# A change to a kernel

A Trainium2 kernel in raw Bass. Each change is traced through the code before it is run; then its result is given, and at the end why.

## The inputs

From the reference program:

~~~python
D_MODEL = 1024
BATCH = 1
SEQ = 256
DEPTH = 2
DEC_BATCH = 1
DEC_SEQ = 64
PAST_LEN = 512
CHUNK = 64
EPS = 1e-6
NEG_INF = -1e30
POOL_WINDOWS = (2, 4, 8, 16)
POOL_GROUPS = 4
POOL_GROUP_DIM = D_MODEL // 8
POOL_WIDTH = POOL_GROUPS * POOL_GROUP_DIM
POOL_HIST = 16 - 1
SWA_HEADS = 8
SWA_KV_HEADS = 2
SWA_HEAD_DIM = 64
SWA_GROUP = SWA_HEADS // SWA_KV_HEADS
SWA_WIDTH = SWA_HEADS * SWA_HEAD_DIM
SWA_KV_WIDTH = SWA_KV_HEADS * SWA_HEAD_DIM
WINDOW = 128
WINDOW_CHUNKS = WINDOW // CHUNK
BAND = WINDOW + CHUNK
NUM_BUCKETS = 32
MAX_DISTANCE = 128
MLA_HEADS = 8
MLA_NOPE_DIM = 64
MLA_ROPE_DIM = 32
MLA_QK_DIM = MLA_NOPE_DIM + MLA_ROPE_DIM
MLA_V_DIM = 64
MLA_Q_LORA = 384
MLA_KV_LORA = 256
MLA_WIDTH = MLA_HEADS * MLA_V_DIM
ROPE_THETA = 10000.0
Q_BLOCK = 128
N_BRANCH = 3
D_FF = -(-8 * D_MODEL // (3 * 256)) * 256
OFF_SWA_Q = POOL_WIDTH
OFF_SWA_K = OFF_SWA_Q + SWA_WIDTH
OFF_SWA_V = OFF_SWA_K + SWA_KV_WIDTH
OFF_MLA_Q = OFF_SWA_V + SWA_KV_WIDTH
~~~

The reference program's inputs, by name, type and shape:

~~~text
x_prompt: float32 [1, 256, 1024]
x_sample: float32 [1, 64, 1024]
cache_mla_latent: float32 [2, 1, 512, 256]
cache_mla_krope: float32 [2, 1, 512, 32]
cache_swa_k: float32 [2, 1, 128, 2, 64]
cache_swa_v: float32 [2, 1, 128, 2, 64]
state_pool: float32 [2, 1, 15, 512]
rel_bias: float32 [32, 8]
norm_mix: float32 [2, 1024]
w_in: float32 [2, 1024, 5024]
pool_w: float32 [2, 4, 128, 128]
pool_scale: float32 [2, 512]
swa_q_norm: float32 [2, 64]
swa_k_norm: float32 [2, 64]
swa_sink: float32 [2, 8]
mla_q_norm: float32 [2, 384]
mla_w_qup: float32 [2, 384, 768]
mla_kv_norm: float32 [2, 256]
mla_w_kvup: float32 [2, 256, 1024]
mla_qk_q_norm: float32 [2, 96]
mla_qk_k_norm: float32 [2, 96]
w_branch_pool: float32 [2, 512, 1024]
w_branch_swa: float32 [2, 512, 1024]
w_branch_mla: float32 [2, 512, 1024]
w_out: float32 [2, 1024, 1024]
norm_ffn: float32 [2, 1024]
w_gate_up: float32 [2, 1024, 5632]
w_down: float32 [2, 2816, 1024]
~~~

## The kernel

This version passes the check below. Parts that the changes do not touch are left out, as marked.

~~~python
import math
from contextlib import ExitStack
import concourse.bass as bass
import numpy as np
from concourse import mybir
F32 = mybir.dt.float32
F32R = mybir.dt.float32r
ALU = mybir.AluOpType
ACT = mybir.ActivationFunctionType
AX = mybir.AxisListType
ds = bass.ds
DEPTH, D, SEQ, DEC, PAST = 2, 1024, 256, 64, 512
T = SEQ + DEC
KC = D // 128
DFF = 2816
FC = DFF // 128
EPS = 1e-6
CHUNK, WINDOW, BAND = 64, 128, 192
MH, QK, NOPE, ROPE = 8, 96, 64, 32
ROWS = NOPE + 2 * ROPE
NKEY = SEQ + DEC + PAST
KP = NKEY // 2
SK = (DEC + PAST) // 2
KB = -(-NKEY // 128)
POOLS = (2, 4, 8, 16)
HIST = 15
FULLW = HIST + SEQ + HIST + DEC
MSCALE = 1.0 / math.sqrt(QK)
U_KVK, U_KVV, U_KV, U_KR, U_QL, U_POOL, U_SK, U_SV, U_SQ, U_PW, U_QUP, U_GATE, U_MERGE, U_OUT, U_FFN, U_DOWN = (
    0, 1, 2, 4, 5, 8, 12, 13, 14, 18, 19, 22, 46, 58, 66, 110)
NU = 132
RING = 4
LEAD = 3
EARLY = 6
WARM = 4
T_KV, T_KR, T_QL, T_POOL, T_SK, T_SV, T_SQ, T_TV, T_PY, T_Q, T_ATT, T_MERGE, T_FFN = (
    0, 2, 3, 6, 10, 11, 12, 16, 18, 22, 30, 71, 87)
NT = 131
QT = 6
ITEMS, SW_ITEMS = 9, 5
BR_GATES = 12
def gate_unit(g):
    return U_GATE + (g if g < BR_GATES else BR_GATES + 3 * (g - BR_GATES))
def branch_unit(b, r):
    return U_GATE + BR_GATES + 3 * r + 1 + b
def gate_tile(g):
    if g < BR_GATES:
        return T_ATT + g + (0 if g < 2 else (g - 2) // 2)
    return T_ATT + BR_GATES + SW_ITEMS + 6 * (g - BR_GATES)
def branch_tile(b, m):
    return T_ATT + BR_GATES + SW_ITEMS + 6 * (m // 2) + 1 + 2 * b + m % 2
def item_tile(i):
    return T_ATT + (4 + 3 * i if i < SW_ITEMS else BR_GATES + SW_ITEMS + 6 * (i - SW_ITEMS) + 5)
N_KV, N_Q, N_SWK, NNORM = 0, 1, 2, 3
NSTAT = NNORM + 2
C_MIX, C_FFN, C_PS, C_SWQ, C_SWK, C_MQ, C_MKV, C_GQ, C_GK, C_SINK, NPAR = 0, 8, 16, 20, 21, 22, 25, 27, 28, 29, 33
K_ONES, K_BLK, K_ID, K_COR, K_EPS, K_OWN, K_COS, K_SIN, NCST = 0, 128, 256, 384, 448, 450, 452, 772, 1092
CACHED = 4
KEY0 = (320, 448, 576, 704, 0, 128, 192)
VSLOT = (3, 4, 5, 6, 0, 1, 2)
HALF = 64
def fresh(kb):
    return slice(0 if kb < KB - 1 else HALF, 128)
def stored(u):
    l, r = divmod(u, NU)
    return l * NU + (r + 6 if r < 2 else r - 2 if r < 8 else r)
VBLK = (0, 64, 128, 256, 320)
PCHUNK = ((1, 256, 0), (0, 192, 640), (0, 0, 768), (1, 0, 1024))
TURNED = (0, 640, 768, 1024, 896, 1152)
SWA = [(0, 64, 0, 0, None), (0, 128, 0, 0, None), (0, 192, 0, 1, 0), (64, 192, 1, 2, 1), (256, 192, 3, 4, 2)]
class Signals:
    def __init__(self, sem):
# ... lines 73 to 95 left out
        self.tile_full = sem("tile_full")
        self.tile_free = sem("tile_free")
        self.stat_full = sem("stat_full")
        self.std_ready = sem("std_ready")
        self.stat_applied = sem("stat_applied")
# ... lines 101 to 126 left out
        self.sq_mq = sem("sq_mq")
# ... lines 128 to 130 left out
        self.ckv_cache_high = sem("ckv_cache_high")
        self.ckv_high = sem("ckv_high")
        self.ckv_ready = sem("ckv_ready")
        self.kr_ready = sem("kr_ready")
        self.win_ready = sem("win_ready")
        self.d_ready = sem("d_ready")
        self.d_high = sem("d_high")
        self.d_low = sem("d_low")
        self.cq_high = sem("cq_high")
        self.cq_ready = sem("cq_ready")
        self.kn_zero = sem("kn_zero")
        self.q_plain = sem("q_plain")
        self.q_pair = sem("q_pair")
        self.q_turned = sem("q_turned")
        self.hist_zero = sem("hist_zero")
        self.pad_rows = sem("pad_rows")
        self.s_full = sem("s_full")
        self.s_sub = sem("s_sub")
        self.p_ready = sem("p_ready")
        self.p_norm = sem("p_norm")
        self.pt_full = sem("pt_full")
        self.pt_copied = sem("pt_copied")
        self.pt_copied_act = sem("pt_copied_act")
        self.yp_high = sem("yp_high")
        self.ya_high = sem("ya_high")
# ... lines 156 to 174 left out
def trunk(nc, w_all, x_in, par_in, cst_in, rb_in, oh_in, lat_in, kr_in, swk_in, swv_in, hist_in,
          y_out, lat_out, kr_out, k_out, v_out, pool_out, scratch):
    base = [(nc.sbuf_base + 63) // 64 * 64]
    def at(name, shape, dt, offset):
        return nc.alloc_sbuf_tensor_at(name, shape, dt, offset=offset)
    def size(shape):
        return int(np.prod(shape[1:])) * 4
    def sb(name, shape, dt=F32):
        t = at(name, shape, dt, base[0])
        base[0] += (size(shape) + 31) // 32 * 32
        return t
    X = sb("X", [128, KC, T])
    AH = sb("AH", [128, KC, T], F32R)
    AL = sb("AL", [128, KC, T], F32R)
    raw = sb("raw", [128, RING, 1024])
    rW = base[0]
    WH = sb("WH", [128, RING, 1024], F32R)
    WF = at("WF", [128, KC, 64], F32, rW + U_KR % RING * 4096)
    WL = sb("WL", [128, RING, 1024], F32R)
    rstd = sb("rstd", [128, T])
    ssum = sb("ssum", [128, T])
# ... lines 196 to 202 left out
    sink2 = sb("sink2", [128, 4])
# ... lines 204 to 206 left out
    SQ = at("SQ", [128, 4, T], F32, r0)
# ... lines 208 to 211 left out
    V = sb("V", [128, 7, 512])
    rQ = base[0]
    Q = sb("Q", [ROWS, MH, T])
# ... lines 215 to 222 left out
    kT = sb("kT", [128, 448])
# ... lines 224 to 228 left out
    BH = at("BH", [128, KC, T], F32R, r1)
    BL = at("BL", [128, KC, T], F32R, r1 + KC * T * 4)
# ... lines 231 to 236 left out
    G = sb("G", [128, 16, T])
# ... lines 238 to 253 left out
    WKH = at("WKH", [128, 2, 1024], F32R, o)
    WKL = at("WKL", [128, 2, 1024], F32R, o + 8192)
    full = at("full", [128, 4, FULLW], F32, o)
    cqH = at("cqH", [128, 3, T], F32R, o + 4 * FULLW * 4)
    cqL = at("cqL", [128, 3, T], F32R, o + (4 * FULLW + 3 * T) * 4)
    vT = at("vT", [128, 448], F32, o + (4 * FULLW + 6 * T) * 4)
    assert (4 * FULLW + 6 * T + 448) * 4 <= 16384
    o += 16384
    krT = at("krT", [96, NKEY], F32, o)
    brel = at("brel", [8, 256], F32, o)
    o += NKEY * 4
    stdk = at("stdk", [128, 2, T], F32, o + 2 * KP * 4)
    sqm = at("sqm", [128, 4, T], F32, o)
    qr = at("qr", [128, 2, 2, T], F32, o)
    krn = at("krn", [128, KB, ROPE], F32, o)
    krs = at("krs", [128, KB, ROPE], F32, o + KB * ROPE * 4)
    ssq = at("ssq", [128, KB, MH], F32, o + 2 * KB * ROPE * 4)
    rk = at("rk", [128, KB, MH], F32, o + 2 * KB * ROPE * 4 + KB * MH * 4)
    krm = at("krm", [128, 2, KB], F32, o + 2 * KB * ROPE * 4 + 2 * KB * MH * 4)
    o += 2 * KP * 4 + 2 * T * 4
    assert o <= nc.sbuf_usable_end and base[0] <= nc.sbuf_usable_end, (o, base[0], nc.sbuf_usable_end)
    fa = at("fa", [128, 2, T], F32, r2)
    fb = at("fb", [128, 2, T], F32, r2 + 2 * T * 4)
    fth = at("fth", [128, 2, T], F32, r2 + 4 * T * 4)
    fab = at("fab", [128, 2, T], F32, r2 + 6 * T * 4)
    fp = at("fp", [128, 2, T], F32, r2 + 8 * T * 4)
    rb = at("rb", [32, 8], F32, rQ + 7 * T * 4)
    onehot = at("onehot", [32, 256], F32, rQ + 7 * T * 4 + 64)
    psum = nc.alloc_psum_tensor("psum", [128, 8, 512], F32)
    s = Signals(nc.alloc_semaphore)
    raw_ready = [nc.alloc_semaphore(f"raw_ready{i}") for i in range(RING)]
    DVE_STEPS, POOL_STEPS = 41, 11
    def tbank(t):
        return 4 + t % 4
    def kbank(kb):
        return 4 + 2 * (kb % 2)
    def sbank(idx):
        return (2, 2, 2, 3, 0)[idx]
    def home(u):
        r = u % NU
        return (WKH[:, r, :], WKL[:, r, :]) if r < U_KV else (WH[:, u % RING, :], WL[:, u % RING, :])
    def col(c, l, rows=slice(0, 128), n=1):
        return par[rows, ds(l * NPAR + c, n)]
    ones = cst[:, K_ONES:K_ONES + 128]
    blk = cst[:, K_BLK:K_BLK + 128]
    ident = cst[:, K_ID:K_ID + 128]
    cos, sin = cst[:, K_COS:K_COS + T], cst[:, K_SIN:K_SIN + T]
# ... lines 301 to 331 left out
    def even_bank(i):
        return 3 if i < SW_ITEMS - 1 else tbank(item_tile(i) + 1)
    def window_out(i, tp):
        b = tbank(item_tile(i))
        out = psum[:, b, tp * 128:tp * 128 + 128] if SWA[i][4] is None else psum[:, (even_bank(i), b)[tp], 0:128]
        return out.rearrange("p (h q) -> p h q", h=2)
# ... lines 338 to 400 left out
        def products(out, slot, c0, cols, high, low, first, last):
            mm(out, WH[:, slot, c0:c0 + cols], high, start=first, stop=False)
            mm(out, WH[:, slot, c0:c0 + cols], low, start=False, stop=False)
            return mm(out, WL[:, slot, c0:c0 + cols], high, start=False, stop=last)
        def open_tile(l, t):
            if t in (T_KR, T_QL):
                pe.wait_ge(s.v_ready if t % 2 else s.kn_ready, l * KB + CACHED)
            elif T_POOL <= t < T_POOL + 4:
                pe.wait_ge(s.v_ready if t % 2 else s.kn_ready, l * KB + KB - (1 if t < T_POOL + 2 else 0))
            elif t >= 4:
                pe.wait_ge(s.tile_free, l * NT + t - 3)
        def dense(l, u, t, between=None):
            open_tile(l, t)
            pe.wait_ge(s.split_ready, l * NU + u + 1)
            out = psum[:, tbank(t), 0:T]
            for k in range(KC):
                if k == KC // 2 and between is not None:
                    between()
                last = products(out, u % RING, k * 128, 128, AH[:, k, :], AL[:, k, :], k == 0, k == KC - 1)
            last.then_inc(s.tile_full, 1)
        def latent_sum(l):
            b = stat_bank(l, N_KV + 1)
            pe.wait_ge(s.sq_kv, l + 1)
            for m in range(2):
                last = mm(psum[:, b, 0:T], ones, SQ[:, m, :], start=m == 0, stop=m == 1)
            last.then_inc(s.stat_full, 1)
# ... lines 427 to 443 left out
        def stat_bank(l, idx):
            if idx >= 4:
                pe.wait_ge(s.std_ready, l * NSTAT + idx - 3)
            return sbank(idx)
        def stat_one(l, n, sem, value, mat, rows, sq, width):
            b = stat_bank(l, n + 1)
            pe.wait_ge(sem, value)
            mm(psum[0:rows, b, 0:width], mat, sq, start=True, stop=True).then_inc(s.stat_full, 1)
        def stat_mix(l, which):
            b = stat_bank(l, 0 if which == 0 else NSTAT - 1)
            pe.wait_ge(s.cst_in, 32)
            pe.wait_ge(s.sq_used, 16 * l + 8 * which + 8)
            mm(psum[:, b, 0:T], ones, ssum[:], start=True, stop=True).then_inc(s.stat_full, 1)
        def turn_rope(l, part):
            if part == 0:
                pe.wait_ge(s.id_in, 16)
                pe.wait_ge(s.cache_kr, 16 * l + 16)
            else:
                pe.wait_ge(s.kr_ready, l + 1)
            for kb in ((0, 1, 2, 3), (4, 5, 6))[part]:
                last = nc.tensor.transpose(psum[:, 3, kb * ROPE:(kb + 1) * ROPE],
                                           krT[64:96, KEY0[kb]:KEY0[kb] + 128], ident[64:96, 64:96])
            last.then_inc(s.kr_turned, 1)
        def rope_columns(l):
            open_tile(l, T_KR)
            pe.wait_ge(s.split_ready, l * NU + U_KR + 1)
            for k in range(KC):
                half = slice(k % 2 * 64, k % 2 * 64 + 64)
                last = mm(psum[half, tbank(T_KR), 0:T], WF[:, k, :], X[:, k, :], start=k < 2, stop=k >= KC - 2)
            last.then_inc(s.tile_full, 1)
# ... lines 474 to 551 left out
            def sample():
                for j in range(2):
                    for hq in range(2):
                        h = 2 * (i - 5) + hq
                        last = mm(psum[hq * 64:hq * 64 + 64, 2 + j, 0:SK], Q[:, h, SEQ:T],
                                  Kt[:, h, SEQ + j * SK:SEQ + (j + 1) * SK], start=True, stop=True)
                return last
            def prompt():
                for b, (bank, c0, _) in enumerate(PCHUNK):
                    nk = (b + 1) * CHUNK
                    for hq in range(2):
                        h = 2 * (i - 5) + hq
                        last = mm(psum[hq * 64:hq * 64 + 64, bank, c0:c0 + nk], Q[:, h, b * CHUNK:b * CHUNK + CHUNK],
                                  Kt[:, h, 0:nk], start=True, stop=True)
                return last
# ... lines 567 to 644 left out
        def gate(l, g):
            if g == BR_GATES:
                pe.wait_ge(s.tile_free, l * NT + item_tile(SW_ITEMS - 1) + 1)
            dense(l, gate_unit(g), gate_tile(g))
        def branch(l, u, t, yh, yl, k0):
            pe.wait_ge(s.split_ready, l * NU + u + 1)
            for m2 in range(2):
                open_tile(l, t + m2)
                for k in range(4):
                    last = products(psum[:, tbank(t + m2), 0:T], u % RING, (4 * m2 + k) * 128, 128,
                                    yh[:, k0 + k, :], yl[:, k0 + k, :], k == 0, k == 3)
                last.then_inc(s.tile_full, 1)
        def ffn_pair(l, j, q0):
            for q in (q0, q0 + 1):
                t = T_FFN + q
                pe.wait_ge(s.tile_free, l * NT + j * 4 + (t - 3))
                pe.wait_ge(s.split_ready, l * NU + j * 4 + (U_FFN + q + 1))
                slot = (U_FFN + q) % RING
                for k in range(KC):
                    last = products(psum[:, tbank(t), 0:T], slot, k * 128, 128, AH[:, k, :], AL[:, k, :],
                                    k == 0, k == KC - 1)
                last.then_inc(s.tile_full, 1)
# ... lines 667 to 807 left out
    def _(act):
        A = nc.scalar.activation
        def high(l, u):
            act.wait_ge(raw_ready[u % RING], (l * (NU // RING) + u // RING + 1) * 16)
            if u >= RING + U_KV and not NU <= u < NU + U_KV:
                act.wait_ge(*used(l, u - RING))
            nc.scalar.copy(home(u)[0], raw[:, u % RING, :]).then_inc(s.high_ready, 2 if u == U_QL else 1)
        def rope_half(l):
            act.wait_ge(s.tile_full, l * NT + T_KR + 1)
            nc.scalar.copy(krt[64:128, 1, :], psum[0:64, tbank(T_KR), 0:T]).then_inc(s.kr_half, 1)
        def cached_first(l):
            lat = lat_in[ds(l, 1)].rearrange("a p c n -> (a p) c n")
            act.dma_start(ckv[:, :, T:T + 128], lat[:, :, 0:128]).then_inc(s.cache_lat[0], 16)
            act.dma_start(krT[64:96, T:NKEY], kr_in[ds(l, 1)].rearrange("a p n -> (a p) n")).then_inc(s.cache_kr, 16)
        def cached_rest(l):
            lat = lat_in[ds(l, 1)].rearrange("a p c n -> (a p) c n")
            act.dma_start(ckv[:, :, T + 128:NKEY], lat[:, :, 128:PAST]).then_inc(s.cache_lat[1], 16)
        def cached_high(l, part):
            keys = (slice(T, T + 128), slice(T + 128, NKEY))[part]
            act.wait_ge(s.cache_lat[part], 16 * l + 16)
            nc.scalar.copy(ckvH[:, :, keys], ckv[:, :, keys]).then_inc(s.ckv_cache_high, 1)
        def norm_chunk(l, which, k, high=True, square=True):
            if high:
                act.wait_ge(s.x_ready, 16 * l + 8 * which + k + 1)
                A(AH[:, k, :], X[:, k, :], ACT.Copy, scale=col((C_MIX, C_FFN)[which] + k, l)).then_inc(s.h_high, 1)
            if square:
                if k >= 4:
                    act.wait_ge(s.sq_used, 16 * l + 8 * which + k - 3)
                A(SQ[:, k % 4, :], X[:, k, :], ACT.Square).then_inc(s.sq_ready, 1)
        def window_query(l, t):
            act.wait_ge(s.tile_free, l * NT + T_SQ + t + 1)
            A(sqw[:, t // 2, :, t % 2 * 64:t % 2 * 64 + 64], qsr[:, t, :].rearrange("p (c q) -> p c q", c=5), ACT.Square) \
                .then_inc(s.sq_swq, 1)
            A(qw[:, t // 2, :, t % 2 * 64:t % 2 * 64 + 64], qsr[:, t, :].rearrange("p (c q) -> p c q", c=5), ACT.Copy,
              scale=col(C_SWQ, l)).then_inc(s.qz_ready, 1)
        def root(l, n, rows, width, count, e=eps):
            idx = n + 1
            act.wait_ge(s.stat_full, l * NSTAT + idx + 1)
            if n == 0:
                act.wait_ge(s.rstd_ready, 2 * l + 1)
            if n >= 2:
                act.wait_ge(s.stat_applied, l * NNORM + n - 1)
            A(stdk[0:rows, n % 2, 0:width], psum[0:rows, sbank(idx), 0:width], ACT.Sqrt, scale=1.0 / count,
              bias=e[0:rows]).then_inc(s.std_ready, 1)
        def rope_rows(l, part):
            b0, b1 = ((0, CACHED), (CACHED, KB))[part]
            act.wait_ge(s.kr_turned, 2 * l + part + 1)
            src = psum[:, 3, b0 * ROPE:b1 * ROPE].rearrange("p (b d) -> p b d", b=b1 - b0)
            nc.scalar.copy(krn[:, b0:b1, :], src).then_inc(s.kr_rows, 1)
            A(krs[:, b0:b1, :], src, ACT.Square).then_inc(s.kr_square, 1)
        def key_square(l, kb):
            act.wait_ge(s.kn_full, l * KB + kb + 1)
            if kb >= 2:
                act.wait_ge(s.k_ssq, l * KB + kb - 1)
            A(sqn[:, kb % 2, :], psum[:, kbank(kb), :], ACT.Square).then_inc(s.k_square, 1)
        def value_copy(l, kb):
            rows = fresh(kb)
            act.wait_ge(s.v_full, l * KB + kb + 1)
            nc.scalar.copy(V[rows, VSLOT[kb], :], psum[rows, kbank(kb) + 1, :]).then_inc(s.v_ready, 1)
        def key_root(l, kb):
            if kb in (0, CACHED):
                act.wait_ge(s.kr_mean, 2 * l + (1 if kb == 0 else 2))
            act.wait_ge(s.k_ssq, l * KB + kb + 1)
            A(rk[:, kb, :], ssq[:, kb, :], ACT.Sqrt, scale=1.0 / QK, bias=krm[:, 1, kb:kb + 1]).then_inc(s.k_std, 1)
        def key_columns(l, kb):
            r0 = fresh(kb).start
            if kb == 0:
                act.wait_ge(s.gains, l + 1)
            act.wait_ge(s.kt_full, 2 * (l * KB + kb) + 1)
            A(Kt[:, 0:4, KEY0[kb] + r0:KEY0[kb] + 128],
              psum[:, 0, :].rearrange("p (h n) -> p h n", h=4)[:, :, r0:128], ACT.Copy,
              scale=kgain[:]).then_inc(s.kt_act, 1)
        def query_pair(l, n):
            act.wait_ge(s.q_turned, 4 * l + n + 1)
            nc.scalar.copy(Q[NOPE:ROWS, 2 * n + 1, :], Q[NOPE:ROWS, 2 * n, :]).then_inc(s.q_pair, 1)
        def root_stream(l, which):
            idx = 0 if which == 0 else NSTAT - 1
            act.wait_ge(s.stat_full, l * NSTAT + idx + 1)
            A(stdk[:, 0, 0:T], psum[:, sbank(idx), 0:T], ACT.Sqrt, scale=1.0 / D, bias=eps).then_inc(s.std_ready, 1)
        def gate_tanh(l, g):
            act.wait_ge(s.tile_free, l * NT + gate_tile(g) + 1)
            A(G[:, g, :], G[:, g, :], ACT.Tanh, scale=0.5).then_inc(s.gate_ready, 1)
        def softmax_exp(l, i):
            act.wait_ge(s.s_sub, l * ITEMS + i + 1)
            if i < 5:
                nk = SWA[i][1]
                A(small[:, 12:16], small[:, 8:12], ACT.Exp)
                for t in range(4):
                    ins = A(Ps[:, t, 0:nk], Ps[:, t, 0:nk], ACT.Exp, bias=small[:, 4 + t:5 + t],
                            accum_out=small[:, 16 + t:17 + t])
                ins.then_inc(s.p_ready, 1)
                return
            c = 5 * (i - SW_ITEMS)
# ... lines 901 to 906 left out
        def turned(l, i):
            if i < 2:
                return
            act.wait_ge(s.pt_full, l * ITEMS + i + 1)
            if i < SW_ITEMS:
                nc.scalar.copy(P2[:], psum[:, 3, 0:256]).then_inc(s.pt_copied_act, 1)
                return
            nc.scalar.copy(PTm[:, 768:1280], psum[:, 2, :]).then_inc(s.pt_copied_act, 1)
        def branch_high(l, i):
            act.wait_ge(s.tile_full, l * NT + item_tile(i) + 1)
            if i < 5:
                for tp in range(2):
                    ins = nc.scalar.copy(yAH[:, 2 * tp:2 * tp + 2, i * 64:i * 64 + 64], window_out(i, tp))
                ins.then_inc(s.ya_high, 1)
                return
            nc.scalar.copy(yAH[:, i - 1, :], psum[:, tbank(item_tile(i)), 0:T]).then_inc(s.ya_high, 1)
        def ffn_high(l, j, f_off):
            act.wait_ge(s.fp_ready, l * FC + j * 2 + (f_off + 1))
            A(actH[:, ds(j * 2 + f_off, 1), :].rearrange("p a n -> p (a n)"), fp[:, f_off % 2, :], ACT.Copy,
              scale=0.5).then_inc(s.act_high, 1)
        def ffn_pair(l, j, p, first=False):
            for q in (2 * p, 2 * p + 1):
# ... lines 929 to 931 left out
                else:
                    u = U_FFN + q + LEAD
                    act.wait_ge(raw_ready[u % RING], (l * (NU // RING) + j + (u // RING + 1)) * 16)
                    act.wait_ge(s.tile_full, l * NT + j * 4 + (T_FFN + q))
                    nc.scalar.copy(WH[:, u % RING, :], raw[:, u % RING, :]).then_inc(s.high_ready, 1)
                if q == 2 * p:
                    if not (first and p == 0):
# ... lines 939 to 946 left out
        for l in range(DEPTH):
# ... lines 948 to 995 left out
            if l > 0:
                act.wait_ge(s.out_k, 2 * 16 * l)
            act.dma_start(kT[:, 256:384], lay(swk_in).rearrange("a p n -> (a p) n")).then_inc(s.cache_k, 16)
            act.wait_ge(s.tile_free, l * NT + T_KV + 2)
            A(SQ[:, 0:2, :], kvr[:], ACT.Square).then_inc(s.sq_kv, 1)
            root(l, N_KV, 128, T, 256)
            high(l, U_POOL)
            act.wait_ge(s.stat_applied, l * NNORM + N_KV + 1)
            nc.scalar.copy(ckvH[:, :, 0:T], ckv[:, :, 0:T]).then_inc(s.ckv_high, 1)
            rope_rows(l, 1)
            act.dma_start(lay(lat_out).rearrange("a p c n -> (a p) c n"), ckv[:, :, 0:T]).then_inc(s.out_lat, 16)
# ... lines 1007 to 1024 left out
            for q in range(10):
# ... lines 1026 to 1028 left out
                if q == 5:
# ... lines 1030 to 1034 left out
                    A(SQ[:, 3, 0:SEQ], kT[:, 0:SEQ], ACT.Square)
                    A(SQ[:, 3, SEQ:T], kT[:, 384:448], ACT.Square).then_inc(s.sq_swk, 1)
                if q == 6:
                    root(l, N_SWK, 128, T, 64)
# ... lines 1039 to 1045 left out
                if q == 1:
                    act.wait_ge(s.stat_applied, l * NNORM + N_Q + 1)
                    nc.scalar.copy(cqH[:], qlr[:]).then_inc(s.cq_high, 1)
                if 4 <= q < 8:
                    act.wait_ge(s.d_ready, 4 * l + q - 3)
                    nc.scalar.copy(dH[:, q - 4, :], tR[:, (q - 4) % 3, :]).then_inc(s.d_high, 1)
                if 6 <= q < 9:
                    window_query(l, q - 6)
            act.wait_ge(s.swq_stat, 2 * l + 2)
            A(rw[:], psum[:, 3, 32:52], ACT.Sqrt, scale=1.0, bias=eps64).then_inc(s.swq_root, 1)
            for g in range(4):
                act.wait_ge(s.tile_full, l * NT + T_PY + g + 1)
                A(yPH[:, g, :], psum[:, tbank(T_PY + g), 0:T], ACT.Copy, scale=col(C_PS + g, l)).then_inc(s.yp_high, 1)
            act.wait_ge(s.qz_ready, 4 * l + 4)
            act.wait_ge(s.cq_ready, 3 * l + 3)
            for u in range(2):
                high(l, U_QUP + u + LEAD)
            for n in range(4):
                if n == 1:
                    high(l, U_QUP + 2 + LEAD)
                act.wait_ge(s.tile_full, l * NT + T_Q + 2 + n + 1)
                for e in range(2):
                    ins = nc.scalar.copy(Q[0:NOPE, 2 * n + e, :], psum[64 * e:64 * e + 64, tbank(T_Q + 2 + n), 0:T])
                ins.then_inc(s.q_plain, 1)
                query_pair(l, n)
            for g in range(2):
                high(l, U_GATE + g + LEAD)
                for h in range(4 * g, 4 * g + 4):
                    act.wait_ge(s.q_pair, 4 * l + 4)
                    if h >= 4:
                        act.wait_ge(s.mq_stat, 8 * l + h - 3)
                    A(sqm[:, h % 4, :], Q[:, h, :], ACT.Square).then_inc(s.sq_mq, 1)
            act.wait_ge(s.stat_applied, l * NNORM + N_SWK + 1)
            act.wait_ge(s.cache_k, 16 * l + 16)
            for e, c0 in ((0, 128), (1, 320)):
                act.dma_start(k_out[ds(l * 2 + e, 1)].rearrange("a p n -> (a p) n"),
                              kT[:, c0:c0 + WINDOW]).then_inc(s.out_k, 16)
            act.wait_ge(s.mq_stat, 8 * l + 8)
            A(rq[:], psum[:, 3, 0:20], ACT.Sqrt, scale=1.0 / QK, bias=eps).then_inc(s.mq_root, 1)
            gate_tanh(l, 0)
            gate_tanh(l, 1)
# ... lines 1087 to 1146 left out
    def _(dve):
        v = nc.vector
        TT, STT = v.tensor_tensor, v.scalar_tensor_tensor
        step = [0]
        def link(l, ins):
            ins.then_inc(s.dve_step, 1)
            step[0] += 1
            dve.wait_ge(s.dve_step, l * DVE_STEPS + step[0])
        def low(l, u):
            wh, wl = home(u)
            dve.wait_ge(s.high_ready, l * NU + u + 1)
            TT(wl, raw[:, u % RING, :], wh.bitcast(F32), ALU.subtract).then_inc(s.split_ready, 1)
        def cached_low(l, part):
            keys = (slice(T, T + 128), slice(T + 128, NKEY))[part]
            dve.wait_ge(s.ckv_cache_high, 2 * l + part + 1)
            TT(ckvL[:, :, keys], ckv[:, :, keys], ckvH[:, :, keys].bitcast(F32), ALU.subtract).then_inc(s.ckv_ready, 1)
        def full_tile(l, t):
            dve.wait_ge(s.tile_full, l * NT + t + 1)
            return psum[:, tbank(t), :]
        def scaled(l, t, out):
            p = full_tile(l, t)
            TT(out, p[:, 0:T], rstd[:], ALU.mult).then_inc(s.tile_free, 1)
        def norm_low(l, which, k):
            dve.wait_ge(s.h_high, 16 * l + 8 * which + k + 1)
            STT(AL[:, k, :], X[:, k, :], col((C_MIX, C_FFN)[which] + k, l), AH[:, k, :].bitcast(F32),
                ALU.mult, ALU.subtract).then_inc(s.h_ready, 1)
        def stream_rstd(l, which):
            dve.wait_ge(s.std_ready, l * NSTAT + (1 if which == 0 else NSTAT))
            v.reciprocal(rstd[:], stdk[:, 0, 0:T]).then_inc(s.rstd_ready, 1)
            dve.wait_ge(s.rstd_ready, 2 * l + which + 1)
        def recip(l, n, rows, width):
            dve.wait_ge(s.std_ready, l * NSTAT + n + 2)
            r = stdk[0:rows, n % 2, 0:width]
            link(l, v.reciprocal(r, r))
            return r
        def rope_mean(l, part):
            b = (slice(0, CACHED), slice(CACHED, KB))[part]
            dve.wait_ge(s.kr_square, 2 * l + part + 1)
            v.tensor_reduce(krm[:, 0, b], krs[:, b, :], AX.X, ALU.add).then_inc(s.kr_sum, 1)
            dve.wait_ge(s.kr_sum, 2 * l + part + 1)
            v.tensor_scalar(krm[:, 1, b], krm[:, 0, b], 1.0 / QK, EPS, ALU.mult, ALU.add).then_inc(s.kr_mean, 1)
# ... lines 1188 to 1201 left out
        def key_columns(l, kb):
            r0 = fresh(kb).start
            if kb == 0:
                dve.wait_ge(s.gains, l + 1)
            dve.wait_ge(s.kt_full, 2 * (l * KB + kb) + 2)
            v.tensor_scalar(Kt[:, 4:8, KEY0[kb] + r0:KEY0[kb] + 128],
                            psum[:, 1, :].rearrange("p (h n) -> p h n", h=4)[:, :, r0:128],
                            kgain[:], None, ALU.mult).then_inc(s.kt_dve, 1)
        def merged_low(l, m):
            dve.wait_ge(s.m_high, 8 * l + m + 1)
            STT(BL[:, m, :], msum[:, m % 2, :], 0.5, BH[:, m, :].bitcast(F32), ALU.mult, ALU.subtract) \
                .then_inc(s.m_ready, 1)
        def branch_low(l, i):
            t = item_tile(i)
            dve.wait_ge(s.ya_high, l * ITEMS + i + 1)
            if i < 5:
                for tp in range(2):
                    yh, yl = (y[:, 2 * tp:2 * tp + 2, i * 64:i * 64 + 64] for y in (yAH, yAL))
                    ins = TT(yl, window_out(i, tp), yh.bitcast(F32), ALU.subtract)
            else:
                ins = TT(yAL[:, i - 1, :], psum[:, tbank(t), 0:T], yAH[:, i - 1, :].bitcast(F32), ALU.subtract)
            ins.then_inc(s.tile_free, 1)
        def gate_out(l, g):
            p = full_tile(l, gate_tile(g))
            TT(G[:, g, :], p[:, 0:T], rstd[:], ALU.mult).then_inc(s.tile_free, 1)
        def softmax_start(l, i):
            dve.wait_ge(s.s_full, l * ITEMS + i + 1)
            if i < 5:
                nk = SWA[i][1]
                sink = sink2[:]
                P = Ps[:, :, 0:nk]
# ... lines 1233 to 1246 left out
            c = 5 * (i - SW_ITEMS)
            STT(small[:, 24:29], small[:, 0:5], -1.0, rq[:, c:c + 5], ALU.mult, ALU.mult).then_inc(s.s_sub, 1)
        def softmax_end(l, i):
            dve.wait_ge(s.p_ready, l * ITEMS + i + 1)
            if i < 5:
                nk = SWA[i][1]
                P = Ps[:, :, 0:nk]
# ... lines 1254 to 1260 left out
            for k, (p0, n) in enumerate(((0, 64), (640, 128), (768, 192), (1024, 256), (64, 576))):
                ins = v.tensor_scalar(Pm[:, p0:p0 + n], Pm[:, p0:p0 + n], small[:, 16 + k:17 + k], None, ALU.mult)
            ins.then_inc(s.p_norm, 1)
        def turned(l, i):
            dve.wait_ge(s.pt_full, l * ITEMS + i + 1)
            if i < 5:
                ins = v.tensor_copy(PTs[:], psum[:, 2, :])
            else:
                ins = v.tensor_copy(PTm[:, 0:768].rearrange("p (a n) -> p a n", a=2), psum[:, 0:2, 0:384])
            ins.then_inc(s.pt_copied, 1)
        def branch_out(l, b, m):
            p = full_tile(l, branch_tile(b, m))
            dve.wait_ge(s.gate_ready, 24 * l + 8 * b + m + 1)
            G_ = G[:, 8 * b + m, :]
            STT(G_, G_, 1.0, p[:, 0:T], ALU.add, ALU.mult).then_inc(s.tile_free, 1)
        def query_rope(l, r):
            p = full_tile(l, T_Q + r)
            TT(qr[:, r, 0, :], p[:, 0:T], cos, ALU.mult)
            for c in range(4):
                src, dst = (slice(32 * b, 32 * b + 32) for b in (c, c ^ 1))
                ins = TT(qr[dst, r, 1, :], p[src, 0:T], sin[src], ALU.mult)
            ins.then_inc(s.tile_free, 1)
            dve.wait_ge(s.tile_free, l * NT + T_Q + r + 1)
            for c in range(2):
                half = slice(64 * c, 64 * c + 64)
                TT(Q[NOPE:ROWS, 4 * r + 2 * c, :], qr[half, r, 0, :], qr[half, r, 1, :], ALU.add).then_inc(s.q_turned, 1)
        def ffn_product(l, j, f_off):
            p = f_off % 2
            dve.wait_ge(s.ab_ready, l * FC + j * 2 + (f_off + 1))
            dve.wait_ge(s.th_ready, l * FC + j * 2 + (f_off + 1))
            STT(fp[:, p, :], fth[:, p, :], 1.0, fab[:, p, :], ALU.add, ALU.mult).then_inc(s.fp_ready, 1)
        def ffn_low(l, j, f_off):
            dve.wait_ge(s.fp_ready, l * FC + j * 2 + (f_off + 1))
            dve.wait_ge(s.act_high, l * FC + j * 2 + (f_off + 1))
            STT(actL[:, ds(j * 2 + f_off, 1), :].rearrange("p a n -> p (a n)"), fp[:, f_off % 2, :], 0.5,
                actH[:, ds(j * 2 + f_off, 1), :].rearrange("p a n -> p (a n)").bitcast(F32),
                ALU.mult, ALU.subtract).then_inc(s.act_ready, 1)
        def ffn_pair(l, j, p, first=False):
# ... lines 1299 to 1301 left out
            for q, out in ((2 * p, fa), (2 * p + 1, fb)):
# ... lines 1303 to 1306 left out
                if first and q == 0:
                    stream_rstd(l, 1)
                dve.wait_ge(s.tile_full, l * NT + j * 4 + (T_FFN + q + 1))
                TT(out[:, p, :], psum[:, tbank(T_FFN + q), 0:T], rstd[:], ALU.mult).then_inc(s.tile_free, 1)
                if q == 2 * p and before:
                    ffn_low(l, j, p - 1)
        v.memset(ssum[:], 0.0).then_inc(s.warm_zero, 1)
        v.memset(par[:, DEPTH * NPAR:(DEPTH + 1) * NPAR], 0.0).then_inc(s.x_ready, KC)
        cached_low(0, 0)
# ... lines 1316 to 1318 left out
        for l in range(DEPTH):
            step[0] = 0
            dve.wait_ge(s.par_in, 16)
            TT(kgain[:], col(C_GK, l), col(C_GQ, l), ALU.mult).then_inc(s.gains, 1)
            for kb in range(CACHED):
                key_scale(l, kb)
# ... lines 1325 to 1344 left out
            TT(WF[:], raw[:, U_KR % RING, :].rearrange("p (k c) -> p k c", k=KC)[:, :, 0:64],
               col(C_MIX, l, n=KC)[:, :, None].to_broadcast([128, KC, 64]), ALU.mult).then_inc(s.split_ready, 1)
            low(l, U_QL)
            low(l, U_QL + 1)
# ... lines 1349 to 1374 left out
            for q in range(10):
# ... lines 1376 to 1382 left out
                elif q < 6:
                    out = kT if q == 4 else vT
                    p = full_tile(l, T_POOL + q)
                    TT(out[:, 0:SEQ], p[:, 0:SEQ], rstd[:, 0:SEQ], ALU.mult)
                    TT(out[:, 384:448], p[:, SEQ:T], rstd[:, SEQ:T], ALU.mult).then_inc(s.tile_free, 1)
                else:
                    scaled(l, T_POOL + q, qsr[:, q - 6, :])
                if q == 0:
                    key_columns(l, KB - 1)
                    r = recip(l, N_Q, 128, T)
                    for c in range(3):
                        ins = STT(qlr[:, c, :], qlr[:, c, :], col(C_MQ + c, l), r, ALU.mult, ALU.mult)
                    ins.then_inc(s.stat_applied, 1)
                    dve.wait_ge(s.split_ready, l * NU + U_POOL + LEAD + 1)
                if q < 8:
                    low(l, U_POOL + q + 1 + LEAD)
                if 3 <= q < 7:
# ... lines 1400 to 1404 left out
                    for a, b, n in ((HIST, 0, SEQ), (2 * HIST + SEQ, SEQ, DEC)):
                        ins = STT(tR[:, g % 3, b:b + n], ws[:, a:a + n], 1.0 / POOLS[g], full[:, g, a:a + n],
                                  ALU.mult, ALU.subtract)
                    ins.then_inc(s.d_ready, 1)
                if q == 5:
                    v.memset(V[0:HALF, VSLOT[KB - 1], :], 0.0).then_inc(s.pad_rows, 1)
# ... lines 1411 to 1424 left out
                    v.tensor_copy(V2[64:128, 0:2, :], p[0:64, 0:256].rearrange("p (e c) -> p e c", e=2)) \
                        .then_inc(s.tile_free, 1)
                else:
                    v.tensor_copy(Vs[:, 3:5, :], p[:, 0:256].rearrange("p (e c) -> p e c", e=2))
                    v.tensor_copy(V2[0:64, 2, :], p[64:128, 128:256])
                    v.tensor_copy(V2[64:128, 2, :], p[0:64, 0:128]).then_inc(s.tile_free, 1)
            dve.wait_ge(s.swq_root, l + 1)
            link(l, v.reciprocal(rw[:], rw[:]))
            for g in range(4):
                dve.wait_ge(s.yp_high, 4 * l + g + 1)
                STT(yPL[:, g, :], psum[:, tbank(T_PY + g), 0:T], col(C_PS + g, l), yPH[:, g, :].bitcast(F32),
                    ALU.mult, ALU.subtract).then_inc(s.tile_free, 1)
            STT(kT[:, 0:SEQ], kT[:, 0:SEQ], col(C_SWK, l), stdk[:, 0, 0:SEQ], ALU.mult, ALU.mult)
            STT(kT[:, 384:448], kT[:, 384:448], col(C_SWK, l), stdk[:, 0, SEQ:T], ALU.mult, ALU.mult) \
                .then_inc(s.stat_applied, 1)
            for r in range(2):
                query_rope(l, r)
            for h in range(2):
                for kv in range(2):
                    n = 2 * h + kv
                    dve.wait_ge(s.q_plain, 4 * l + n + 1)
                    v.tensor_copy(sink2[h * 64:h * 64 + 64, 2 * kv:2 * kv + 2],
                                  col(C_SINK + h, l, slice(kv * 64, kv * 64 + 64), 3)[:, 0:3:2]) \
                        .then_inc(s.tile_free, 1 if n < 3 else MH - QT + 1)
            dve.wait_ge(s.out_rest, 5 * 16 * (l + 1))
            gate_out(l, 0)
            gate_out(l, 1)
            dve.wait_ge(s.mq_root, l + 1)
            link(l, v.reciprocal(rq[:], rq[:]))
            link(l, v.tensor_scalar(rq[:], rq[:], MSCALE, None, ALU.mult))
            dve.wait_ge(s.bias_in, 128)
            softmax_start(l, 0)
            for i in range(SW_ITEMS):
                softmax_end(l, i)
                gate_out(l, 2 + 2 * i)
                gate_out(l, 3 + 2 * i)
# ... lines 1461 to 1476 left out
            for r in range(4):
# ... lines 1478 to 1484 left out
                for q in range(2):
                    p = full_tile(l, t0 + 2 + q)
                    dve.wait_ge(s.gate_ready, 24 * l + 16 + 2 * r + q + 1)
                    STT(mt[:, q, :], gm[:, q, :], 1.0, p[:, 0:T], ALU.add, ALU.mult).then_inc(s.tile_free, 1)
            merged_low(l, 6)
            merged_low(l, 7)
            for m in range(KC):
# ... lines 1492 to 1494 left out
                dve.wait_ge(s.wo_full, 8 * l + m + 1)
                TT(X[:, m, :], psum[:, m % 4, 0:T], X[:, m, :], ALU.add).then_inc(s.x_ready, 1)
                dve.wait_ge(s.x_ready, 16 * l + 8 + m + 1)
            norm_low(l, 1, 7)
# ... lines 1499 to 1505 left out
            for half in range(2):
# ... lines 1507 to 1512 left out
                for m in range(4):
                    k = 4 * half + m
                    dve.wait_ge(s.down_full, 8 * l + k + 1)
                    TT(X[:, k, :], psum[:, k, 0:T], X[:, k, :], ALU.add).then_inc(s.x_ready, 1)
            assert step[0] == DVE_STEPS, ("DVE_STEPS", step[0])
    @block.gpsimd
    def _(pool):
        g_ = nc.gpsimd
        step = [0]
        def link(l, ins):
            ins.then_inc(s.pool_step, 1)
            step[0] += 1
            pool.wait_ge(s.pool_step, l * POOL_STEPS + step[0])
        def sum_squares(l, which, k0=1, k1=KC):
            c = 16 * l + 8 * which
            for k in range(k0, k1):
                pool.wait_ge(s.sq_ready, c + k + 1)
                if k == 1:
                    g_.tensor_tensor(ssum[:], SQ[:, 0, :], SQ[:, 1, :], ALU.add).then_inc(s.sq_used, 2)
                else:
                    pool.wait_ge(s.sq_used, c + k)
                    g_.tensor_tensor(ssum[:], ssum[:], SQ[:, k % 4, :], ALU.add).then_inc(s.sq_used, 1)
        def low(l, u):
            pool.wait_ge(s.high_ready, l * NU + u + 1)
            g_.tensor_tensor(WL[:, u % RING, :], raw[:, u % RING, :], WH[:, u % RING, :].bitcast(F32), ALU.subtract) \
                .then_inc(s.split_ready, 1)
        def ab(l, j, p):
            pool.wait_ge(s.tile_free, l * NT + j * 4 + (T_FFN + 2 * p + 2))
            g_.tensor_tensor(fab[:, p, :], fa[:, p, :], fb[:, p, :], ALU.mult).then_inc(s.ab_ready, 1)
        def sum_query_squares(l):
            pool.wait_ge(s.sq_q, l + 1)
            link(l, g_.tensor_tensor(SQ[:, 0, :], SQ[:, 0, :], SQ[:, 1, :], ALU.add))
            g_.tensor_tensor(SQ[:, 0, :], SQ[:, 0, :], SQ[:, 2, :], ALU.add).then_inc(s.q_sum, 1)
# ... lines 1546 to 1558 left out
        for l in range(DEPTH):
# ... lines 1560 to 1603 left out
            for j in range(4):
                for u in range(3):
                    low(l, gate_unit(BR_GATES + j) + u + LEAD)
                for m in (2 * j, 2 * j + 1):
                    pool.wait_ge(s.tile_free, l * NT + branch_tile(1, m) + 1)
                    g_.tensor_tensor(G[:, m, :], G[:, m, :], G[:, 8 + m, :], ALU.add).then_inc(s.gsum_ready, 1)
            for m in range(KC):
                pool.wait_ge(s.tile_free, l * NT + T_MERGE + 4 * (m // 2) + 2 + m % 2 + 1)
                pool.wait_ge(s.gsum_ready, 8 * l + m + 1)
                if m >= 2:
                    pool.wait_ge(s.m_ready, 8 * l + m - 1)
                g_.tensor_tensor(msum[:, m % 2, :], mt[:, m % 2, :], G[:, m, :], ALU.add).then_inc(s.msum_ready, 1)
            sum_squares(l, 1)
            ab(l, 0, 0)
# ... lines 1618 to 1624 left out
def kernel(x_prompt, x_sample, cache_mla_latent, cache_mla_krope, cache_swa_k, cache_swa_v,
# ... lines 1626 to 1631 left out
    def tiles(w):
        k, m = w.shape
        return w.reshape(k // 128, 128, m // 128, 128).transpose(2, 0, 1, 3)
    def units(ts):
        n = -(-len(ts) // 8)
        out = np.zeros((8 * n, 128, 128), np.float32)
        out[:len(ts)] = ts
        return out.reshape(n, 8, 128, 128).transpose(0, 2, 1, 3).reshape(n, 128, 1024)
    def by_m(w):
        return units(tiles(w).reshape(-1, 128, 128))
# ... lines 1642 to 1644 left out
    off = np.cumsum([0, 512, 512, 128, 128, 384, 256, 32, 3072])
    stream = []
    for l in range(DEPTH):
        wi = a32(w_in)[l]
        part = [wi[:, off[i]:off[i + 1]] for i in range(8)]
        w_pool, w_sq, w_sk, w_sv, w_ql, w_kv, w_kr, w_g = part
        kr2 = np.concatenate([w_kr, w_kr[:, swap]] * 2, axis=1)
        kvup = a32(mla_w_kvup)[l].reshape(256, MH, 128)
        kup = kvup[:, :, :64].reshape(256, 512)
        vup = kvup[:, :, 64:].reshape(256, 512)
        qup = a32(mla_w_qup)[l].reshape(384, MH, QK)
        qrope = qup[:, :, NOPE:].reshape(384, MH // 2, 4, ROPE // 2)[:, :, [0, 3, 1, 2]].reshape(384, MH * ROPE)
        qup = np.concatenate([qrope, qup[:, :, :NOPE].reshape(384, MH * NOPE)], axis=1)
        wg, wu = a32(w_gate_up)[l, :, :DFF], a32(w_gate_up)[l, :, DFF:]
        tb = [tiles(a32(w_branch_pool)[l]), tiles(a32(w_branch_swa)[l][pair]), tiles(a32(w_branch_mla)[l])]
        gates = by_m(w_g)
        br = lambda b, r: units(np.concatenate([tb[b][2 * r], tb[b][2 * r + 1]]))
        mixed = [gates[:BR_GATES]]
        for r in range(4):
            mixed += [gates[BR_GATES + r:BR_GATES + r + 1], br(0, r), br(1, r)]
        for r in range(4):
            mixed += [gates[16 + 2 * r:18 + 2 * r], br(2, r)]
        gu = np.stack([by_m(wg), by_m(wu)], axis=1).reshape(2 * FC, 128, 1024)
        down = tiles(a32(w_down)[l]).reshape(2, 4, FC, 128, 128).transpose(0, 2, 1, 3, 4).reshape(-1, 128, 128)
        stream += [by_m(w_kv), by_m(kr2), by_m(w_ql), by_m(kup),
# ... lines 1670 to 1675 left out
    def cols(g):
        return a32(g).reshape(-1, 128).T
    par = np.zeros((128, DEPTH, NPAR), np.float32)
    for l in range(DEPTH):
# ... lines 1680 to 1682 left out
        par[:, l, C_SWQ] = np.tile(a32(swa_q_norm[l]), 2)
        par[:, l, C_SWK] = np.tile(a32(swa_k_norm[l]), 2)
# ... lines 1685 to 1697 left out
    cos, sin = np.cos(ang), np.sin(ang)
# ... lines 1699 to 1705 left out
    cst[:, K_COS:K_COS + T] = np.tile(cos, (8, 1))
# ... lines 1707 to 1734 left out
    args = [nc.dram_tensor(k, a.shape, F32, kind="ExternalInput").ap() for k, a in arrays.items()]
    args += [nc.dram_tensor(k, shape, F32, kind="ExternalOutput").ap() for k, shape in outs.items()]
    args.append(nc.dram_tensor("scratch", (8, 64 * 257), F32, kind="Internal").ap())
# ... lines 1738 to 1747 left out
    return tuple(np.ascontiguousarray(o) for o in outs)
~~~

## The check

Each version is built for the chip and then run in the instruction-level simulator with its race detector on. The run must end, and the outputs must be finite and agree with the reference within bounds. A version can fail by a data race, a semaphore race, a deadlock, NaN or inf, wrong values, a read of memory that it has not written, or a refusal by the build. The simulator fills memory that was never written with NaN and refuses most reads of bytes that still belong to an earlier tile. The race detector takes semaphore waits and drains, with what follows from them, as order. Queue order serves between TensorE's matmuls and transposes, except in the row-tile case below; on another engine it does not order a compute instruction's write after an earlier compute instruction's read, whatever the distance. It also counts as data races, when nothing orders them, two engines on one PSUM bank and 32-partition quadrant, reads included; two matmuls from different row tiles of one tiling mode into one bank and quadrant; and two Pool instructions in which different Q7 cores both read or both write the same 16 partitions, the cores being counted from each operand's start partition. A wait on an engine's compute instruction covers its earlier compute instructions. Most reads of SBUF or PSUM bytes last written under another tensor's name are refused, padding included.

## Change 1, to the kernel above

~~~diff
--- before.py
+++ after.py
@@ -140,6 +140,7 @@
         self.cq_ready = sem("cq_ready")
         self.kn_zero = sem("kn_zero")
         self.q_plain = sem("q_plain")
+        self.q_sine = sem("q_sine")
         self.q_pair = sem("q_pair")
         self.q_turned = sem("q_turned")
         self.hist_zero = sem("hist_zero")
@@ -264,7 +265,7 @@
     o += NKEY * 4
     stdk = at("stdk", [128, 2, T], F32, o + 2 * KP * 4)
     sqm = at("sqm", [128, 4, T], F32, o)
-    qr = at("qr", [128, 2, 2, T], F32, o)
+    qr = at("qr", [128, 2, T], F32, o)
     krn = at("krn", [128, KB, ROPE], F32, o)
     krs = at("krs", [128, KB, ROPE], F32, o + KB * ROPE * 4)
     ssq = at("ssq", [128, KB, MH], F32, o + 2 * KB * ROPE * 4)
@@ -282,7 +283,7 @@
     psum = nc.alloc_psum_tensor("psum", [128, 8, 512], F32)
     s = Signals(nc.alloc_semaphore)
     raw_ready = [nc.alloc_semaphore(f"raw_ready{i}") for i in range(RING)]
-    DVE_STEPS, POOL_STEPS = 41, 11
+    DVE_STEPS, POOL_STEPS = 43, 11
     def tbank(t):
         return 4 + t % 4
     def kbank(kb):
@@ -878,7 +879,10 @@
               psum[:, 0, :].rearrange("p (h n) -> p h n", h=4)[:, :, r0:128], ACT.Copy,
               scale=kgain[:]).then_inc(s.kt_act, 1)
         def query_pair(l, n):
-            act.wait_ge(s.q_turned, 4 * l + n + 1)
+            if n % 2:
+                act.wait_ge(s.tile_free, l * NT + T_Q + n)
+            else:
+                act.wait_ge(s.q_turned, 2 * l + n // 2 + 1)
             nc.scalar.copy(Q[NOPE:ROWS, 2 * n + 1, :], Q[NOPE:ROWS, 2 * n, :]).then_inc(s.q_pair, 1)
         def root_stream(l, which):
             idx = 0 if which == 0 else NSTAT - 1
@@ -1063,9 +1067,10 @@
             for n in range(4):
                 if n == 1:
                     high(l, U_QUP + 2 + LEAD)
-                act.wait_ge(s.tile_full, l * NT + T_Q + 2 + n + 1)
+                t = T_Q + (1, 3, 4, 5)[n]
+                act.wait_ge(s.tile_full, l * NT + t + 1)
                 for e in range(2):
-                    ins = nc.scalar.copy(Q[0:NOPE, 2 * n + e, :], psum[64 * e:64 * e + 64, tbank(T_Q + 2 + n), 0:T])
+                    ins = nc.scalar.copy(Q[0:NOPE, 2 * n + e, :], psum[64 * e:64 * e + 64, tbank(t), 0:T])
                 ins.then_inc(s.q_plain, 1)
                 query_pair(l, n)
             for g in range(2):
@@ -1274,16 +1279,21 @@
             G_ = G[:, 8 * b + m, :]
             STT(G_, G_, 1.0, p[:, 0:T], ALU.add, ALU.mult).then_inc(s.tile_free, 1)
         def query_rope(l, r):
-            p = full_tile(l, T_Q + r)
-            TT(qr[:, r, 0, :], p[:, 0:T], cos, ALU.mult)
+            p = full_tile(l, T_Q + 2 * r)
             for c in range(4):
                 src, dst = (slice(32 * b, 32 * b + 32) for b in (c, c ^ 1))
-                ins = TT(qr[dst, r, 1, :], p[src, 0:T], sin[src], ALU.mult)
-            ins.then_inc(s.tile_free, 1)
-            dve.wait_ge(s.tile_free, l * NT + T_Q + r + 1)
+                if r == 1 and c == 0:
+                    dve.wait_ge(s.q_plain, 4 * l + 1)
+                ins = TT(qr[dst, r, :], p[src, 0:T], sin[src], ALU.mult)
+                if r == 1 and c == 0:
+                    ins.then_inc(s.tile_free, 1)
+            ins.then_inc(s.q_sine, 1)
+            dve.wait_ge(s.q_sine, 2 * l + r + 1)
+            link(l, TT(p[:, 0:T], p[:, 0:T], cos, ALU.mult))
             for c in range(2):
                 half = slice(64 * c, 64 * c + 64)
-                TT(Q[NOPE:ROWS, 4 * r + 2 * c, :], qr[half, r, 0, :], qr[half, r, 1, :], ALU.add).then_inc(s.q_turned, 1)
+                ins = TT(Q[NOPE:ROWS, 4 * r + 2 * c, :], p[half, 0:T], qr[half, r, :], ALU.add)
+                ins.then_inc(s.tile_free if c else s.q_turned, 1)
         def ffn_product(l, j, f_off):
             p = f_off % 2
             dve.wait_ge(s.ab_ready, l * FC + j * 2 + (f_off + 1))
@@ -1434,18 +1444,20 @@
                 dve.wait_ge(s.yp_high, 4 * l + g + 1)
                 STT(yPL[:, g, :], psum[:, tbank(T_PY + g), 0:T], col(C_PS + g, l), yPH[:, g, :].bitcast(F32),
                     ALU.mult, ALU.subtract).then_inc(s.tile_free, 1)
+            for r in range(2):
+                query_rope(l, r)
             STT(kT[:, 0:SEQ], kT[:, 0:SEQ], col(C_SWK, l), stdk[:, 0, 0:SEQ], ALU.mult, ALU.mult)
             STT(kT[:, 384:448], kT[:, 384:448], col(C_SWK, l), stdk[:, 0, SEQ:T], ALU.mult, ALU.mult) \
                 .then_inc(s.stat_applied, 1)
-            for r in range(2):
-                query_rope(l, r)
             for h in range(2):
                 for kv in range(2):
                     n = 2 * h + kv
-                    dve.wait_ge(s.q_plain, 4 * l + n + 1)
-                    v.tensor_copy(sink2[h * 64:h * 64 + 64, 2 * kv:2 * kv + 2],
-                                  col(C_SINK + h, l, slice(kv * 64, kv * 64 + 64), 3)[:, 0:3:2]) \
-                        .then_inc(s.tile_free, 1 if n < 3 else MH - QT + 1)
+                    if n > 0:
+                        dve.wait_ge(s.q_plain, 4 * l + n + 1)
+                    ins = v.tensor_copy(sink2[h * 64:h * 64 + 64, 2 * kv:2 * kv + 2],
+                                        col(C_SINK + h, l, slice(kv * 64, kv * 64 + 64), 3)[:, 0:3:2])
+                    if n > 0:
+                        ins.then_inc(s.tile_free, 1 if n < 3 else MH - QT + 1)
             dve.wait_ge(s.out_rest, 5 * 16 * (l + 1))
             gate_out(l, 0)
             gate_out(l, 1)
@@ -1654,7 +1666,8 @@
         vup = kvup[:, :, 64:].reshape(256, 512)
         qup = a32(mla_w_qup)[l].reshape(384, MH, QK)
         qrope = qup[:, :, NOPE:].reshape(384, MH // 2, 4, ROPE // 2)[:, :, [0, 3, 1, 2]].reshape(384, MH * ROPE)
-        qup = np.concatenate([qrope, qup[:, :, :NOPE].reshape(384, MH * NOPE)], axis=1)
+        qnope = qup[:, :, :NOPE].reshape(384, MH * NOPE)
+        qup = np.concatenate([qrope[:, :128], qnope[:, :128], qrope[:, 128:], qnope[:, 128:]], axis=1)
         wg, wu = a32(w_gate_up)[l, :, :DFF], a32(w_gate_up)[l, :, DFF:]
         tb = [tiles(a32(w_branch_pool)[l]), tiles(a32(w_branch_swa)[l][pair]), tiles(a32(w_branch_mla)[l])]
         gates = by_m(w_g)
~~~

### Trace

1. The hunks, in order.
- Signals: new semaphore `q_sine`.
- `qr` shrinks from [128,2,2,T] to [128,2,T], at the same offset `o`.
- `DVE_STEPS` goes from 41 to 43.
- ScalarE `query_pair`: odd n waits on `tile_free`, even n on `q_turned` counted by two per layer.
- ScalarE nope copies read tiles T_Q + 1, 3, 4, 5.
- DVE `query_rope`: reads tiles T_Q and T_Q+2, forms the sine products in `qr`, multiplies PSUM by cos in place, then adds into `Q`.
- DVE main body: the two `kT` STTs now follow `query_rope`; sink copy n=0 loses its wait and its increment.
- Host: the columns of `qup` are reordered.

2. Host order against tiles. T_Q is 22. The new columns give 22 rope0, 23 nope0, 24 rope1, 25 to 27 nope1 to nope3. ScalarE takes n=0 from 23 and n=1,2,3 from 25,26,27, with heads 2n and 2n+1 in the two halves. DVE takes 22 and 24. The mapping agrees. The PE lines that issue these tiles are left out.

3. Does the `tile_free` count still reach 30 for layer 0? The four T_PY frees bring it to 22. `query_rope(0)` adds one at its c=1 add (23). `query_rope(1)` adds one at its first sine product (24) and one at its c=1 add (25). Sink copies n=1,2 add one each (27), and n=3 adds `MH - QT + 1` = 3, making 30 = T_ATT. `NT` is kept.

4. Are banks reused safely? `tbank` gives 22→6, 23→7, 24→4, 25→5, 26→6, 27→7. Tile 26 opens at `tile_free` 23, which follows both adds that read bank 6. Tile 27 opens at 24; that increment is on a DVE product issued after `dve.wait_ge(s.q_plain, 4 * l + 1)`, and `q_plain` sits on the last ScalarE read of tile 23. Both reuses are covered.

5. In-place PSUM multiply. The four sine products read p, and the cos multiply then writes p. Queue order would not order that write after the reads, but `dve.wait_ge(s.q_sine, 2 * l + r + 1)` comes between, with values 1, 2 and then 3, 4. The `link` orders the adds after the write. Two extra links per layer make 41 + 2 = 43, matching the constant. p is fp32, and each TT has only one PSUM input, as the Trainium skill's PSUM page requires. Nothing is illegal here.

6. `query_pair` values in layer 0. n=0 waits `q_turned` 1 (head 0 add); n=1 waits `tile_free` 23 (head 2 add); n=2 waits `q_turned` 2 (head 4 add); n=3 waits `tile_free` 25 (head 6 add). Each wait names the add it needs. In layer 1, `q_turned` 3 and 4 and `NT` + 23 and 25 follow the same pattern.

7. Could the new `q_plain` wait close a cycle? ScalarE issues `q_plain` 1 after tile 23 and after `high` of units 22 and 23. Unit 19 holds blocks 0 to 7, which end in tile 24, and tile 24 needs only `tile_free` 21. `used` is left out, so its exact value is not shown. Tile 27 needs 24, which needs only `q_plain` 1 and tile 24. No cycle appears in the printed lines.

8. The moved `kT` STTs read `stdk[:, 0, ...]`. Who overwrites those bytes next? NKEY is 832 and KP is 416, so `stdk` starts at o + 3328, and slot 0 covers [3328, 4608). The new `qr` covers [0, 2560), so `query_rope`, now running first, does not touch it. `sqm` starts at o with 1280-byte slots: slot 2 is [2560, 3840) and slot 3 is [3840, 5120). Both overlap slot 0 of `stdk`.

9. What orders the `sqm` writes after the STT reads? ScalarE writes `sqm[:, h % 4, :]` for h=2 and h=3 after only `act.wait_ge(s.q_pair, 4 * l + 4)`; the `mq_stat` wait begins at h=4. `q_pair` is ScalarE's own semaphore, so its link to DVE comes through `query_pair`. The strongest of those is n=3, with `tile_free` ≥ 25.

10. That count of 25 is reached at the c=1 add of `query_rope(1)`. The DVE order is now: both `query_rope` calls, then `STT(kT[:, 0:SEQ], ...)`, then `STT(kT[:, 384:448], ...)`. Both STTs come after the add, so the wait does not cover them. In the old order the STTs preceded `query_rope`, and the wait on `q_turned` 4 covered their reads of `stdk`. The move takes that cover away.

11. Could another wait close it? Before h=2, ScalarE also runs `high(l, U_GATE + LEAD)`, which waits on `raw_ready` and on `used` for unit 21. Unit 21 feeds tile 27, whose opening needs `tile_free` 24, which is before the STTs. The wait on `s.stat_applied` for N_SWK, which would cover both STTs, stands after the whole `sqm` loop. `tile_full` 28 for n=3 depends on the same 24. The sink copies that follow the STTs increment `tile_free` to 26 and beyond, and ScalarE waits for that only at `gate_tanh`, later. No printed wait orders the pair.

12. The remaining places. `sqm` slots 0 and 1 overlap `qr`; the `qr` reads end with the adds, and count 25 covers them. Sink copy n=0 follows the `q_plain` wait inside `query_rope(1)`, so its dropped wait is still met. The `k_out` DMA still follows `stat_applied`, so moving `kT` later does not harm it.

13. Forecast. The one fault found is ScalarE's `sqm` writes at h=2 and h=3 against DVE's reads of `stdk[:, 0]` in the moved STTs: the same partitions, overlapping bytes, no semaphore path. Even where timing lets the STTs finish first, a detector that takes semaphore waits and drains, with what follows from them, as order, and not timing, should report it, so a data race is expected. What could overturn this is a hidden dependence behind `used` or the weight DMA.

Verdict before the run: it fails with a data race (chance of passing: 9 in 100).

### Result

The version failed with a data race.

~~~text
RaceCondition: Single-core race (core 0)
WRITE(sqm_115) without proper synchronization with prior op READ(stdk_114) which is DVE instruction #138, but this WRITE is only synchronized with DVE instructions through #137.
Prior Instruction I-8220 : DVE TensorScalarPtr out=[dt.float32@kT_80_set:[[448, 128], [1, 256]]] in=[dt.float32@kT_80_set:[[448, 128], [1, 256]], dt.float32@par_60_set+21:[[99, 128], [1, 1]], dt.float32@stdk_114_set:[[640, 128], [1, 256]]] op0=AluOpType.mult reverse0=False op1=AluOpType.mult reverse1=False apply_transpose=False is_tensor_scalar_addr=False is_scalar_tensor_tensor=True is_tensor_tensor_scan=False negate_second_output=False 
Current Instruction I-6718 : ACT Activation wait:S[q_pair]>=4 out=[dt.float32@sqm_115_set+640:[[1280, 128], [1, 320]]] in=[dt.float32@Q_73_set+640:[[2560, 128], [1, 320]], 0, 1, 0] func=ActivationFunctionType.Square  update:S[sq_mq]++1
~~~

## Trying a fix

Steps 9 to 11 found it: ACT's write at `sqm_115_set+640` is h=2, slot 2, under `q_pair` ≥ 4, which reaches DVE #137, the last add; #138 is the first `kT` STT. Waiting for `stat_applied` at h=2 covers both moved STTs and keeps the new order.

~~~diff
--- before.py
+++ after.py
@@ -1080,4 +1080,6 @@
                     if h >= 4:
                         act.wait_ge(s.mq_stat, 8 * l + h - 3)
+                    if h == 2:
+                        act.wait_ge(s.stat_applied, l * NNORM + N_SWK + 1)
                     A(sqm[:, h % 4, :], Q[:, h, :], ACT.Square).then_inc(s.sq_mq, 1)
             act.wait_ge(s.stat_applied, l * NNORM + N_SWK + 1)
~~~

The count is 3 in layer 0 and 6 in layer 1, reached on the second STT, so both reads of `stdk` precede slots 2 and 3. The STTs need nothing that ScalarE issues later, so no deadlock follows, and no increment is added. The remaining risk is a left-out reader of the later `kT`, or a TensorE wait that the first race hid. Chance of passing: 83 in 100.

The patched version passed the check.

The run confirms the wait at h=2 for both layers in the simulator; the patched version was not run on a chip. It cures the fault and keeps the new order. ScalarE's squares from h=2 on can no longer overlap the two STTs. The later `stat_applied` wait, before the `k_out` DMA, now repeats one already met. By the printed lines, another place to mend is DVE's order: both STTs before `query_rope(l, 1)`.

## Why change 1 failed

The deciding rule is the check's: a write by one engine over bytes that another engine reads needs a wait that follows from the read. In the kernel before the change, the STTs stood ahead of `query_rope`, so ScalarE's wait for `q_turned` 4 covered their reads. The Trainium skill's architecture page calls unsynchronised access to the same memory a real hazard, so a chip is exposed too; whether its timing would ever lose the race is not known.

The trace in hindsight. The forecast of the data race was right. Steps 8 to 10 decided it and hold. Step 13's doubt about `used` and the weight DMA rested on left-out lines; the message settles it, since it finds no order past the last add. Step 7's finding of no cycle also leaned on left-out lines; the patched version ran to the end, which settles it for both layers. The message names slot 2 alone, but step 8's overlap of slot 3 is real by arithmetic: bytes 3840 to 4608 past `o` are shared, and the wait at h=2 covers that write too.

To carry over. When a read is moved later on its engine in a kernel whose buffers share bytes, check whether the wait guarding the next writer of those bytes is still met by the read itself or by something ordered after it.
